# A change to a kernel

A Trainium2 kernel in raw Bass. Each change is traced through the code before it is run; then its result is given, and at the end why.

## The inputs

From the reference program:

~~~python
D_MODEL = 1024
BATCH = 1
SEQ = 512
DEPTH = 2
GRID_W = 64
CTX_LEN = 256
N_MIXERS = 2
N_CONV_LAYERS = (DEPTH + 1) // 2
N_ATTN_LAYERS = DEPTH // 2
CONV_WIDTH = 31
HEAD_DIM = 64
N_HEADS = D_MODEL // HEAD_DIM
N_KV_HEADS = N_HEADS // 4
GQA_GROUP = N_HEADS // N_KV_HEADS
QKV_DIM = (N_HEADS + 2 * N_KV_HEADS) * HEAD_DIM
WINDOW = 128
BLOCK = 128
ROPE_BASE = 10000.0
D_FF = 2816
FFN_CONV_WIDTH = 3
EPS = 1e-6
NEG = -1e30
DEPTH_2 = 1
MIX_WIDTH = D_MODEL
ATTN_HEADS = 6
ATTN_KV_HEADS = 2
ATTN_GROUP = ATTN_HEADS // ATTN_KV_HEADS
ATTN_WIDTH = ATTN_HEADS * HEAD_DIM
ATTN_KV_WIDTH = ATTN_KV_HEADS * HEAD_DIM
BLOCK_Q = 128
N_BUCKETS = 32
MAX_EXACT = N_BUCKETS // 2
MAX_DISTANCE = WINDOW
RWKV_HEADS = 6
RWKV_HEAD_DIM = 64
RWKV_WIDTH = RWKV_HEADS * RWKV_HEAD_DIM
D_DECAY_LORA = 32
D_AAA_LORA = 32
D_MV_LORA = 16
D_GATE_LORA = 64
RWKV_SHIFT_COLS = 3 * RWKV_WIDTH + D_DECAY_LORA + D_AAA_LORA + D_GATE_LORA
MEM_TOKENS = 256
MEM_HEADS = 4
CONV_WIDTH_2 = 3
def setup_inputs(seed=0):
    out = dict(first_inputs(seed))
    for name, value in second_inputs(seed + 1).items():
        if name != "x":
            out[name + "_2"] = value
    return out
def setup_inputs(seed=0):
    import zlib
    import numpy as np
    out = dict(_drawn_inputs(seed))
    spreads = {}
    factors = {'norm1_g': 3.09,
     'conv_b_pw1': 8.0,
     'conv_b_dw': 4.605,
     'conv_ln_g': 2.749,
     'conv_ln_b': 7.936,
     'conv_b_pw2': 4.519,
     'attn_sink': 64.0,
     'ffn_b_dw': 4.151,
     'attn_q_norm_2': 5.678,
     'attn_k_norm_2': 5.225,
     'attn_sinks_2': 41.488,
     'rwkv_w2_2': 8.394,
     'rwkv_k_k_2': 26.946,
     'rwkv_ln_b_2': 33.91,
     'mem_norm_g_2': 6.989,
     'mem_q_norm_2': 8.0,
     'mem_k_norm_2': 8.0,
     'conv_b_2': 11.91,
     'rel_bias_2': 4.381,
     'rwkv_a2_2': 3.026,
     'rwkv_k_a_2': 4.545,
     'rwkv_ln_w_2': 6.387,
     'ffn_norm_g_2': 2.743}
    for name, (base, spread) in spreads.items():
        noise = np.random.default_rng([zlib.crc32(name.encode()), seed]).standard_normal(out[name].shape)
        drawn = base * np.exp(spread * noise) if base else spread * noise
        out[name] = jnp.asarray(drawn.astype(out[name].dtype))
    for name, factor in factors.items():
        out[name] = (out[name] * factor).astype(out[name].dtype)
    return out
~~~

## The kernel

This version passes the check below. Parts that the changes do not touch are left out, as marked.

~~~python
from contextlib import ExitStack
import concourse.bass as bass
from concourse import mybir
import numpy as np
P = 128
D = 1024
KD = D // P
SEQ = 512
CTX = 256
TOK = SEQ + CTX
DFF = 2816
FT = DFF // P
HALF = FT // 2
HD = 64
# ... lines 15 to 20 left out
KAPPA = float(np.exp(-0.5))
NEG = -1e30
F32 = mybir.dt.float32
F32R = mybir.dt.float32r
U32 = mybir.dt.uint32
ALU = mybir.AluOpType
# ... lines 27 to 32 stand in the diff
    ("c", 8), ("c_ctx", 8), ("ada_b", 96), ("norm1_g", 16), ("norm2_g", 16), ("final_g", 8),
    ("conv_b_pw1", 16), ("conv_w_dw", 8 * TAPS), ("conv_b_dw", 8), ("conv_ln_g", 8), ("conv_ln_b", 8),
    ("conv_b_pw2", 8), ("ffn_w_dw", 2 * 3 * 2 * FT), ("ffn_b_dw", 2 * 2 * FT),
    ("mix_norm_g_2", 8), ("mem_norm_g_2", 8), ("ffn_norm_g_2", 8), ("conv_w_2", 3 * 2 * FT),
# ... lines 37 to 68 left out
def constants():
# ... lines 70 to 84 left out
    inv = np.float32(10000.0) ** (-np.arange(n_freq, dtype=np.float32) / np.float32(n_freq))
    pos = np.arange(SEQ)
    row, col = (pos // 64).astype(np.float32), (pos % 64).astype(np.float32)
    ang = np.concatenate([row[None] * inv[:, None], col[None] * inv[:, None]], 0).astype(np.float32)
    cos, sin = np.tile(np.cos(ang), (4, 1)), np.tile(np.sin(ang), (4, 1))
    q, k = np.arange(P)[:, None], np.arange(P)[None]
    before = np.where(k >= q, 0.0, NEG).astype(np.float32)
    after = np.where(k <= q, 0.0, NEG).astype(np.float32)
    first = np.concatenate([rot, low, high, cos, sin, before, after], 1)
    anti = eye[:, ::-1].copy()
# ... lines 95 to 105 stand in the diff
    inside = (dist >= 0) & (dist < 128)
    dd = np.clip(dist, 0, 127)
    large = 16 + (np.log(np.maximum(dd, 1).astype(np.float32) / np.float32(16)) / np.float32(np.log(128 / 16))
                  * np.float32(16)).astype(np.int32)
    bucket = np.where(dd < 16, dd, np.minimum(large, 31))
    hot = np.zeros((P, 384), np.float32)
# ... lines 112 to 115 left out
class Program:
    def __init__(self, nc, ctx, A):
# ... lines 118 to 124 left out
        def at(name, offset, shape, dt=F32):
# ... lines 126 to 153 left out
        self.one = at("one", region(32), [8])
# ... lines 155 to 198 left out
        def nxt(name, shape, dt=F32):
            nonlocal o
            t = at(name, o, shape, dt)
            o += int(np.prod(shape)) * 4
            return t
# ... lines 204 to 229 left out
        self.k2_hi = nxt("k2_hi", [2, SEQ], F32R)
        self.fr2 = nxt("fr2", [2 * P], F32R)
        assert o <= r_g + 2 * 640 * 4
        o = r_g + 2 * 640 * 4
        self.pj_r = at("pj_r", o, [17, SEQ], F32R)
# ... lines 235 to 241 stand in the diff
        self.w0b = nxt("w0b", [384])
        r_av = o
        self.av = nxt("av", [3, SEQ])
        assert o <= r_g + 2 * HALF * TOK * 4, o - r_g
        o = r_av
        self.hot = nxt("hot", [384])
        self.rr = nxt("rr", [384])
        self.relb = nxt("relb", [8])
        self.tz = at("tz", r_s + 13312, [6, 2 * P])
        o = r_s
        self.sig = nxt("sig", [4, 384])
        self.ex = nxt("ex", [3, SEQ])
        self.dd = nxt("dd", [2, SEQ])
        self.hq = nxt("hq", [2, SEQ])
        o = r_s
        self.m4 = nxt("m4", [2, 6, 512])
# ... lines 258 to 265 stand in the diff
        o = r_mkv
        self.x0 = nxt("x0", [384])
# ... lines 268 to 274 stand in the diff
        self.ps = ctx.enter_context(nc.psum_tensor("ps", [P, 4096], F32))
    def sem(self, name, counting=True):
        return self.ctx.enter_context(self.nc.semaphore(name))
    def pair(self, n, lo=0, hi=TOK):
        return self.ps[:, n * 1024 + lo:n * 1024 + hi]
# ... lines 280 to 297 left out
def build_in(nc, ctx, A, out, stop):
    M = Program(nc, ctx, A)
    sem = M.sem
    ident, ones, head1 = M.kb[:, 0:P], M.kb[:, P:2 * P], M.kb[:, 2 * P:3 * P]
# ... lines 302 to 445 left out
    def high(act, name, it, u):
# ... lines 447 to 457 left out
        act.activation(M.w_hi[:, slot, 0:K * P], M.raw[:, slot, 0:K * P], ACT.Copy).then_inc(hi_ready, 1)
# ... lines 459 to 469 left out
    def tile_products(pe, name, u, t0, tn, k):
        K, q0 = ROWS_OF[name], Q0[name]
        slot, pair = (q0 + u) % 2, PW1_PAIR[u] if name == "pw1" else (q0 + u) % 4
        hi, lo = moved(name)
# ... lines 474 to 488 left out
        for n, (t0, tn) in enumerate(segs):
# ... lines 490 to 496 left out
        for step in range(KD + LAG):
# ... lines 498 to 531 left out
    def start_sp(sp):
# ... lines 533 to 551 left out
        sp.dma_start(M.sinks[:, 0:16], A["attn_sink"][0:1, :].to_broadcast([P, 16])).then_inc(s_cst, 16)
        sp.dma_start(M.sinks[:, 16:22], A["attn_sinks_2"][0:1, :].to_broadcast([P, 6])).then_inc(s_cst, 16)
# ... lines 554 to 558 left out
    def ada_first_load(eng, tiles):
        for n in tiles:
            eng.dma_start(M.ada_first[n], ada_src[:, 0, :, n * 256:(n + 1) * 256]).then_inc(s_ada[n], 16)
# ... lines 562 to 617 left out
    def start_act(act):
        for k in range(KD):
            act.wait_ge(start_t, done(k + 1))
            act.activation(M.h[:, k, :], M.pair(k % 3), ACT.Copy).then_inc(start_c, 1)
        for n, bank in enumerate(PRM_BANKS):
# ... lines 623 to 639 left out
        at = mods_at(g) + n % 4 // 2 * P
# ... lines 641 to 660 left out
    def group_act(act, g, layer, column):
# ... lines 662 to 665 left out
        act.activation(rows_, M.ps[:, mods_at(g):mods_at(g) + 256], ACT.Copy).then_inc(mod_rows, 1)
        act.wait_ge(mod_rows, done(g + 1))
        at = layer * 6 * D + column
# ... lines 669 to 750 left out
    def norm_source(eng, name, k):
        if name == "ln":
            eng.wait_ge(cv_cent, done(k + 1))
            return M.cv[:, k, 0:TOK]
        if name == "n10":
            eng.wait_ge(start_c, done(k + 1))
        else:
            eng.wait_ge(h_ready, done(H[NORM_H[name]] - 8 + k + 1))
# ... lines 759 to 767 left out
        for t0, tn in (BOTH if w == TOK else LAT):
# ... lines 769 to 784 left out
    def add_square_dve(dve, name, k):
# ... lines 786 to 791 left out
        dve.tensor_tensor(M.n_t[:, 0, 0:w], M.n_sq[:, k % 2, 0:w], M.n_t[:, 0, 0:w], ALU.add).then_inc(sq_used, 1)
    def early_act(act, stream, m):
        if stream in EARLY and m:
            square_act(act, EARLY[stream], m - 1)
        if stream == "down11":
            if m < KD:
                act.wait_ge(mem_t, done(m + 1))
                act.activation(M.h[:, m, SEQ:TOK], M.pair(m % 4, SEQ, SEQ + CTX), ACT.Copy).then_inc(mem_ready, 1)
# ... lines 800 to 825 left out
    def parts_act(act, X, k):
        t0, t1 = X.cols
# ... lines 828 to 836 left out
        act.activation(X.hi[:, k, :], M.h[:, k, t0:t1], ACT.Identity, scale=X.gain(k), bias=0.0).then_inc(X.high, 1)
        if k >= 2:
            act.wait_ge(X.sum, done(k - 1))
        for n, g in enumerate(X.squares):
            dst = M.n_sq if k else M.n_t
            ins = act.activation(dst[:, n, t0:t1], M.h[:, k, t0:t1], ACT.Square, scale=g(k) if g else 1.0)
        ins.then_inc(X.sq, 1)
    def parts_dve(dve, X, k):
        t0, t1 = X.cols
        dve.wait_ge(X.high, done(k + 1))
        dve.scalar_tensor_tensor(out=X.lo[:, k, :], in0=M.h[:, k, t0:t1], scalar=X.gain(k),
                                 in1=X.hi[:, k, :].bitcast(F32), op0=ALU.mult, op1=ALU.subtract).then_inc(X.x, 1)
# ... lines 849 to 853 left out
        for n in range(len(X.squares)):
            ins = dve.tensor_tensor(M.n_t[:, n, t0:t1], M.n_sq[:, n, t0:t1], M.n_t[:, n, t0:t1], ALU.add)
        ins.then_inc(X.sum, 1)
# ... lines 857 to 883 left out
    def mix_stats_dve(dve):
# ... lines 885 to 887 left out
        dve.tensor_tensor(M.rt0[:, :], odd(3), M.rt0[:, :], ALU.add).then_inc(mix_t, 1)
# ... lines 889 to 901 left out
    def norm_act(act, name):
# ... lines 903 to 915 left out
        for k in range(KD):
# ... lines 917 to 923 left out
            for s, t0, t1 in norm_segs(name):
                scale, shift = scale_of(name, k, s)
                ins = act.activation(dst[:, t0:t1], M.n_t[:, k % 2, t0:t1], fn, scale=scale, bias=shift)
            act.drain()
            act.activation(M.x_hi[:, k, 0:w], M.n_y[:, k % 2, 0:w], ACT.Copy).then_inc(y_ready, 1)
# ... lines 929 to 948 left out
    def prime(eng, sems):
        for s_ in sems:
            eng.drain().then_inc(s_, LEAD)
# ... lines 952 to 984 left out
    M.rows_out_t = rows_out
# ... lines 986 to 990 left out
    DVE_TAPS = TAPS - PE_TAPS
    NEXT_AT = 18
    def pw1_dve(dve):
        q0 = Q0["pw1"]
        cw = COL["conv_w_dw"]
        def gated(j):
            dve.wait_ge(tile_done, done(q0 + 2 * j + 2))
            dve.wait_ge(gate_ready, done(j + 1))
            for t0, t1, at in ((0, SEQ, VLAT), (SEQ, TOK, VCTX)):
                ins = dve.scalar_tensor_tensor(out=M.vp[:, j, at:at + t1 - t0], in0=M.pair(j % 2, t0, t1),
                                               scalar=M.col("conv_b_pw1", j), in1=M.gate[:, j % 2, t0:t1],
                                               op0=ALU.add, op1=ALU.mult)
            ins.then_inc(v_ready, 1)
        dve.wait_ge(zero_ready, done(3))
        gated(0)
        for j in range(8):
            dve.wait_ge(v_ready, done(j + 1))
            dve.wait_ge(pe_taps, done(j + 1))
            for i in range(DVE_TAPS):
# ... lines 1010 to 1012 left out
                for n, (t0, t1, at) in enumerate(((0, SEQ, VLAT), (SEQ, TOK, VCTX))):
# ... lines 1014 to 1016 left out
                    step = 2 * (DVE_TAPS * j + i) + n
                    if i:
                        dve.wait_ge(tap_done, done(step - 1))
# ... lines 1020 to 1051 left out
        for t0, t1, half in ((0, 384, 0), (384, SEQ, 1), (SEQ, TOK, 1)):
# ... lines 1053 to 1055 left out
        for t0, tn in BOTH:
# ... lines 1057 to 1059 left out
    def diag_pool(pool, j):
        if j >= 2:
            pool.wait_ge(pe_taps, done(j - 1))
        for tap in range(PE_TAPS):
            c = COL["conv_w_dw"] + tap * 8 + j
            ins = pool.tensor_scalar(M.diag[j % 2][tap], ident, M.prm[:, c:c + 1], None, ALU.mult)
        ins.then_inc(diag_ready, 1)
    def cv_sum_pool(pool, j):
# ... lines 1068 to 1072 left out
        if j == 1:
            pool.tensor_tensor(M.cv_sum, halves(0), halves(1), ALU.add).then_inc(cv_sum, 1)
            return
        pool.wait_ge(cv_sum, done(j - 1))
        pool.tensor_tensor(M.cv_sum, M.cv_sum, halves(j), ALU.add).then_inc(cv_sum, 1)
# ... lines 1078 to 1086 left out
    def mean_dve(dve):
        pair = Q0["pw2"] % 4
        dve.wait_ge(mu_ready, done(1))
        for k in range(KD):
            dve.scalar_tensor_tensor(out=M.cv[:, k, :], in0=M.pair(pair), scalar=-1.0 / D, in1=M.cv[:, k, :],
                                     op0=ALU.mult, op1=ALU.add).then_inc(cv_cent, 1)
    def pw2_act(act):
        q0 = Q0["pw2"]
        for m in range(8):
            high(act, "pw2", m // 4, m % 4)
            act.wait_ge(tile_done, done(q0 + m + 1))
            for s, (t0, tn) in enumerate(BOTH):
                o = M.pair((q0 + m) % 4, t0, t0 + tn)
                ins = act.activation(o, o, ACT.Identity, scale=M.mods[:, 16 + m, s:s + 1],
                                     bias=M.b2g1[:, s, m:m + 1])
            ins.then_inc(f_res, 1)
            early_act(act, "pw2", m)
        early_act(act, "pw2", 8)
    def pw2_dve(dve):
        q0 = Q0["pw2"]
        for m in range(8):
            dve.wait_ge(f_res, done(m + 1))
            dve.tensor_tensor(M.h[:, m, :], M.pair((q0 + m) % 4), M.h[:, m, :], ALU.add).then_inc(evac, 1)
# ... lines 1110 to 1120 left out
    def up_act(act, b, hf, w):
# ... lines 1122 to 1124 left out
        for it, u in chunks(act, 2 * HALF):
# ... lines 1126 to 1135 left out
            for t, pr, dst in ((0, pa, M.f_a), (1, pb, M.f_b)):
                ins = act.activation(dst[:, slot, 0:w], M.pair(pr, 0, w), ACT.Identity,
                                     scale=ffn_cols(b, zero_tap, t, hf, j), bias=ffn_cols(b, None, t, hf, j))
            ins.then_inc(mid_ready, 1)
# ... lines 1140 to 1143 left out
            act.activation(g_hi[:, bass.ds(j, 1), 0:w], M.pair(pb, 0, w), ACT.Copy).then_inc(ghi_ready, 1)
    def up_dve(dve, b, hf, w):
# ... lines 1146 to 1149 left out
        for it, u in chunks(dve, 2 * HALF):
            if b == 2:
                o = M.pair((q0 + u) % 4, 0, w)
                dve.wait_ge(tile_done, done(q0 + 4 * it + u + 1))
                ins = dve.tensor_tensor(o, o, M.rt[:, :], ALU.mult)
                if u % 2:
                    ins.then_inc(scaled, 1)
# ... lines 1157 to 1162 left out
            for n, tap in enumerate(t for t in range(3) if SHIFTS[b][t]):
# ... lines 1164 to 1166 left out
                for t, pr, dst in ((0, pa, M.f_a), (1, pb, M.f_b)):
                    for t0, t1 in segs:
                        o0, o1 = (t0 - sh, t1) if sh < 0 else (t0, t1 - sh)
                        ins = dve.scalar_tensor_tensor(
# ... lines 1171 to 1173 left out
            ins.then_inc(taps_ready, 1)
# ... lines 1175 to 1239 left out
    def att_pe(pe, X):
# ... lines 1241 to 1248 left out
        def turn(u):
            x = X.units[u]
            pe.wait_ge(att_n, done(X.u0 + u + 1))
            for m, (k0, nk, _) in enumerate(x.parts):
                j = X.piece[u] + m
                if j >= 3:
                    eng, count = X.pieces[j - 3]
# ... lines 1256 to 1285 left out
    def bring_out(eng, copy, X, u, which, turned, brought):
        x, g = X.units[u], X.group_of[u]
        for m, (k0, nk, by) in enumerate(x.parts):
# ... lines 1289 to 1291 left out
            eng.wait_ge(turned, done(X.t0 + j + 1))
            if g >= 2:
                eng.wait_ge(att_o, done(X.g0 + g - 1))
# ... lines 1295 to 1297 left out
    def att_dve(dve, X):
# ... lines 1299 to 1312 left out
        def low(g):
            grp = X.groups[g]
            dve.wait_ge(att_h, done(X.g0 + g + 1))
            dve.tensor_tensor(grp.lo, grp.acc, grp.hi.bitcast(F32), ALU.subtract).then_inc(att_x, 1)
# ... lines 1317 to 1325 left out
    def att_act(act, X):
        n_u = len(X.units)
        def exps(u):
            x, b = X.units[u], u % 4
            act.wait_ge(att_m, done(X.u0 + u + 1))
            if u >= 3:
                act.wait_ge(att_t, done(X.t0 + X.turned[u - 3]))
# ... lines 1333 to 1337 left out
        def high_part(g):
            grp = X.groups[g]
            act.wait_ge(att_o, done(X.g0 + g + 1))
            act.activation(grp.hi, grp.acc, ACT.Copy).then_inc(att_h, 1)
# ... lines 1342 to 1353 left out
    def qkv_act(act):
        q0 = Q0["qkv"]
        def split(n):
            act.wait_ge(q_sum, done(n + 1))
            act.activation(M.q2[0:HD, n, 0, :], rope_ps(n)[0:HD, :], ACT.Copy)
            act.activation(M.q2[HD:P, n, 1, :], rope_ps(n)[HD:P, :], ACT.Copy).then_inc(q_hi, 1)
        for n in range(12):
# ... lines 1361 to 1363 left out
            if n < 8:
                if n >= 4:
                    act.wait_ge(q_sum, done(n - 3))
                act.activation(M.qs[:, n % 4, :], M.pair(pr, 0, SEQ), ACT.Copy).then_inc(evac, 1)
            else:
                dst = (M.k_ if n < 10 else M.v_)[:, n % 2, :]
                act.activation(dst, M.pair(pr), ACT.Copy).then_inc(evac, 1)
# ... lines 1371 to 1403 left out
    def qkv_dve(dve):
# ... lines 1405 to 1410 left out
        for n, x in enumerate(rope_tiles()):
# ... lines 1412 to 1416 left out
            if n < 8:
                dve.tensor_tensor(rope_ps(n), rope_ps(n), M.gate[:, n % 2, 0:SEQ], ALU.add).then_inc(q_sum, 1)
            else:
                dve.tensor_tensor(x, rope_ps(n), M.gate[:, n % 2, 0:SEQ], ALU.add).then_inc(rope_c, 1)
# ... lines 1421 to 1450 left out
    def prep_act(act):
        for g in range(4):
            act.wait_ge(turn_t, done(g + 1 + g // 2))
            act.activation(M.k_hi[:, g, :], M.pair(DUP_PAIR[g]), ACT.Copy).then_inc(turn_c, 1)
# ... lines 1455 to 1463 left out
    def groups1():
        eye_r, ones_r = M.fr[:, 0:P], M.fr[:, P:2 * P]
        before, after = M.fr[:, 2 * P:3 * P], M.fr[:, 3 * P:4 * P]
        out_ = []
        for g in range(4):
            for i in range(4):
                lo, hi = max(i - 1, 0), min(i + 1, 3)
                nb = (hi - lo + 1) * P
                nk = CTX + nb
                heads = []
# ... lines 1474 to 1510 left out
    def wo_dve(dve):
        q0 = Q0["wo"]
        for m in range(8):
            dve.wait_ge(tile_done, done(q0 + m + 1))
            o = M.h[:, m, 0:SEQ]
            dve.scalar_tensor_tensor(out=o, in0=M.pair((q0 + m) % 4, 0, SEQ), scalar=M.mods[:, 48 + 16 + m, 0:1],
                                     in1=o, op0=ALU.mult, op1=ALU.add).then_inc(evac, 1)
# ... lines 1518 to 1520 left out
    class Steps:
        def __init__(self, name, names):
            self.sem, self.names, self.next = sem(name), names, 0
        def after(self, eng, name):
            eng.wait_ge(self.sem, done(self.names.index(name) + 1))
        def mark(self, ins, name):
            assert self.names[self.next] == name, (self.names[self.next], name)
            self.next += 1
            ins.then_inc(self.sem, 1)
# ... lines 1530 to 1583 stand in the diff
        act.wait_ge(g_ready, done(4 * HALF))
        act.dma_start(M.ks[:, :], A["k_second"]).then_inc(s_k2, 16)
        act.dma_start(M.lw[0:32, :], A["rwkv_w2_2"][0]).then_inc(s_k2, 16)
        act.dma_start(M.lw[32:64, :], A["rwkv_a2_2"][0]).then_inc(s_k2, 16)
        act.dma_start(M.lw[64:128, :], A["rwkv_g2_2"][0]).then_inc(s_k2, 16)
        act.dma_start(M.w0b[:, :], A["rwkv_w0_2"][0:1, :].to_broadcast([P, 384])).then_inc(s_k2, 16)
# ... lines 1590 to 1643 left out
        V_S.mark(dve.scalar_tensor_tensor(out=x if i in (3, 6, 7) else odd(r, w), in0=x, scalar=M.col(gain),
                                          in1=odd(r, w), op0=ALU.mult, op1=ALU.mult), f"head{i}")
# ... lines 1646 to 1711 left out
    BIAS_BANK = (0, 1, 3)
    def w_in_act(act):
# ... lines 1714 to 1717 left out
        for p in range(17):
# ... lines 1719 to 1736 left out
            if p == 9:
                T_S.after(act, "mkd")
                for b in (0, 1):
                    ins = act.activation(M.x_hi[:, 2 * b:2 * b + 2, SEQ:TOK], halves(odd(b)), ACT.Copy)
# ... lines 1741 to 1746 left out
            if p == 12:
# ... lines 1748 to 1751 left out
                for g in (0, 1):
                    ins = act.activation(M.k2_hi[:, g, :], odd(g), ACT.Copy)
# ... lines 1754 to 1759 left out
            if p == 15:
                T_S.after(act, "bias")
                for n in range(3):
                    ins = act.activation(M.bias[:, 2 * n:2 * n + 2, :], halves(odd(BIAS_BANK[n])), ACT.Copy,
                                         scale=1.0 / SCALE)
                S_S.mark(ins, "bhi")
    def w_in_dve(dve):
# ... lines 1767 to 1781 left out
        for p in range(17):
# ... lines 1783 to 1801 left out
            if p == 10:
                S_S.after(dve, "mkhi")
                for b in (0, 1):
                    ins = dve.tensor_tensor(M.x_lo[:, 2 * b:2 * b + 2, SEQ:TOK], halves(odd(b)),
# ... lines 1806 to 1810 left out
            if p == 13:
                S_S.after(dve, "khi")
                for g in (0, 1):
                    ins = dve.tensor_tensor(M.k2_lo[g][:, :], odd(g), M.k2_hi[:, g, :].bitcast(F32), ALU.subtract)
                V_S.mark(ins, "klo")
            if p == 16:
                S_S.after(dve, "bhi")
                for n in range(3):
                    ins = dve.scalar_tensor_tensor(out=M.bias_lo[:, 2 * n:2 * n + 2, :], in0=halves(odd(BIAS_BANK[n])),
# ... lines 1820 to 1823 left out
    def groups2():
        out_ = []
        for i in range(4):
            lo = max(i - 1, 0)
            nb = (i - lo + 1) * P
            heads = []
# ... lines 1830 to 1855 left out
        for hh in range(4):
            rows_ = slice(HD * (hh % 2), HD * (hh % 2) + HD)
            heads = []
# ... lines 1859 to 1873 left out
    r_t = [M.pj[:, 5 + c, :] for c in C3]
    k_t = [M.pj[:, 8 + c, :] for c in C3]
# ... lines 1876 to 1878 left out
    kk_t = [M.pj[:, 3, :], M.pj[:, 4, :], M.pj[:, 15, :]]
    a_t = [M.av[:, c, :] for c in C3]
# ... lines 1881 to 1925 left out
    def rw_pre_act(act):
# ... lines 1927 to 1950 left out
        def exps(c):
# ... lines 1952 to 1954 left out
            for n in N4:
# ... lines 1956 to 1959 left out
                ins = act.activation(M.ex[:, 2, t], sums(c)[:, n, 0, :], ACT.Exp, scale=KAPPA, bias=minus)
# ... lines 1961 to 2009 left out
    def by_parity(hh):
        at = (6 + hh % 2) * 512 + (hh // 2) * HD
        return M.ps[:, at:at + HD]
    def bank(b, n=384, at=0):
        return M.ps[:, b * 512 + at:b * 512 + at + n]
    def heads(ap, h=3):
        return ap.rearrange("p (h x) -> p h x", h=h)
    def of_parity(ap, p):
        return ap.rearrange("p (c a x) -> p a c x", c=3, a=2)[:, p, :, :]
    STATE_AT = 256
# ... lines 2020 to 2065 stand in the diff
            if q_ == 0:
                if n:
                    V_S.after(pe, f"yn{n - 1}")
            else:
                S_S.after(pe, f"tok{q_ - 2}{n}" if q_ == 2 else f"yt{n - 1}") if q_ == 2 or n else None
# ... lines 2071 to 2097 stand in the diff
            for c in C3:
                for hh in (2 * c, 2 * c + 1):
                    pe.matmul(place(hh), M.tok[:, 0, hh * HD:(hh + 1) * HD], M.u[:, hh * HD:(hh + 1) * HD],
                              start=True, stop=False, skip_group_check=True)
                for hh in (2 * c, 2 * c + 1):
                    mm = pe.matmul(place(hh), M.tok[:, 1, hh * HD:(hh + 1) * HD], M.tok[:, 2, hh * HD:(hh + 1) * HD],
# ... lines 2104 to 2110 stand in the diff
                    pe.matmul(by_parity(hh), M.m4[:, n % 2, hh, 3 * P:4 * P], M.tok[:, 2, hh * HD:(hh + 1) * HD],
                              start=True, stop=False)
                for hh in (2 * c, 2 * c + 1):
                    mm = pe.matmul(by_parity(hh), M.m4[:, n % 2, hh, P:2 * P], M.u[:, hh * HD:(hh + 1) * HD],
# ... lines 2115 to 2119 left out
        def turned(n):
            V_S.after(pe, f"yn{n}")
            for c in C3:
                mm = pe.transpose(bank(6, P, c * P), M.y[:, c * P:(c + 1) * P], ident)
            T_S.mark(mm, f"yt{n}")
        V_S.after(pe, "ezs")
        for n in N4:
# ... lines 2127 to 2166 stand in the diff
        def turned(n):
            T_S.after(act, f"yt{n}")
            for c in C3:
                ins = act.activation(M.y1[:, c, :], bank(6, P, c * P), ACT.Identity,
                                     scale=M.col("rwkv_ln_w_2", c), bias=M.col("rwkv_ln_b_2", c))
            S_S.mark(ins, f"yt{n}")
        def high_part(n):
            V_S.after(act, f"y3{n}")
            S_S.mark(act.activation(M.x_hi[:, 3:6, n * P:(n + 1) * P], M.y1[:, :, :], ACT.Copy), f"hi{n}")
        def tokens(n, q_):
            T_S.after(act, f"tok{q_}{n}")
# ... lines 2178 to 2202 stand in the diff
            V_S.mark(dve.copy_predicated(M.m4[:, n % 2, hs, :],
                                         k_mask4.bitcast(U32).unsqueeze(1).to_broadcast([P, 3, 512]),
                                         heads(M.ps[:, 1536 * gr:1536 * (gr + 1)])), f"mask{gr}{n}")
            V_S.after(dve, f"mask{gr}{n}")
            V_S.mark(level(dve, n, 0, gr), f"lv0{gr}{n}")
        def inv_start(n, gr):
            hs = slice(3 * gr, 3 * gr + 3)
# ... lines 2210 to 2224 stand in the diff
            return M.gn[:, i, :].unsqueeze(2).to_broadcast([P, 6, HD])
        def state_and_variance(n):
            T_S.after(dve, f"y{n}")
            if n < 3:
                ps_s = M.ps[:, 7 * 512 + STATE_AT:7 * 512 + STATE_AT + 192].rearrange("p (c x) -> p c x", c=3)
                if n:
                    dve.tensor_tensor(M.z[:, :, :], ps_s, M.z[:, :, :], ALU.add)
                    dve.drain()
                for c in C3:
                    src = M.z[:, c, :] if n else ps_s[:, c, :]
                    ins = dve.tensor_scalar(M.z[:, c, :], src, M.cend[:, 3, c, n:n + 1], None, ALU.mult)
# ... lines 2236 to 2249 left out
        def normed(n):
# ... lines 2251 to 2254 left out
        def gated(n):
            S_S.after(dve, f"yt{n}")
            for c in C3:
                b = M.h[:, 2 * c + n // 2, SEQ + (n % 2) * P:SEQ + (n % 2 + 1) * P]
                dve.tensor_tensor(M.y1[:, c, :], M.y1[:, c, :], b, ALU.add)
            dve.drain()
            V_S.mark(dve.tensor_tensor(M.y1[:, :, :], M.y1[:, :, :], M.pj[:, 0:3, n * P:(n + 1) * P], ALU.mult), f"y3{n}")
        def low_part(n):
# ... lines 2263 to 2280 stand in the diff
        q0 = Q0["w_out"]
        def final(m):
            o = M.h[:, m, 0:SEQ]
            dve.scalar_tensor_tensor(out=o, in0=o, scalar=M.col("final_g", m), in1=M.r1[:, :], op0=ALU.mult, op1=ALU.mult)
        final(0)
        for m in range(8):
# ... lines 2287 to 2291 left out
            dve.tensor_tensor(o, M.pair((q0 + m) % 4, 0, SEQ), o, ALU.add).then_inc(evac, 1)
# ... lines 2293 to 2295 left out
    M.n_param_dma = count_param_dmas()
# ... lines 2297 to 2309 left out
    def _(pool):
        prime(pool, [P_S.sem, lo_ready, zero_ready, diag_ready, cv_sum])
# ... lines 2312 to 2319 left out
        pool.wait_ge(start_c, done(3 + KD))
        pool.memset(M.vp[:, :, :], 0.0).then_inc(zero_ready, 1)
        for name in used_streams:
# ... lines 2323 to 2328 stand in the diff
                continue
            if name == "pw1":
                pw1_pool(pool)
# ... lines 2332 to 2342 left out
        for st in order:
# ... lines 2344 to 2380 left out
        for st in order:
# ... lines 2382 to 2428 left out
        for st in order:
# ... lines 2430 to 2483 left out
~~~

## The check

Each version is built for the chip and then run in the instruction-level simulator with its race detector on. The run must end, and the outputs must be finite and agree with the reference within bounds. A version can fail by a data race, a semaphore race, a deadlock, NaN or inf, wrong values, a read of memory that it has not written, or a refusal by the build. The simulator fills memory that was never written with NaN and refuses most reads of bytes that still belong to an earlier tile.

## Change 1, to the kernel above

~~~diff
--- before.py
+++ after.py
@@ -27,6 +27,7 @@
 ACT = mybir.ActivationFunctionType
 AX = mybir.AxisListType
 LEAD = 8
+LEVELS = 6
 def done(n):
     return n + LEAD
 PARAM_ROWS = [
@@ -95,11 +96,13 @@
     s, t = q, k
     strict, upto = (s < t).astype(np.float32), (s <= t).astype(np.float32)
     tri = np.concatenate([upto, strict], 1)
-    mask = np.concatenate([strict, upto, strict, upto], 1)
-    levels = []
-    for e in range(7):
+    sb, tb = s % HD, np.arange(HD)[None]
+    blocks = np.concatenate([(sb < tb).astype(np.float32), np.repeat((s < HD).astype(np.float32), HD, 1)], 1)
+    mask = np.concatenate([blocks, upto, strict, upto], 1)
+    levels = [(sb == tb).astype(np.float32)]
+    for e in range(LEVELS):
         b = 1 << e
-        levels.append(((s // (2 * b) == t // (2 * b)) & (s // b % 2 == 0) & (t // b % 2 == 1)).astype(np.float32))
+        levels.append(((sb // (2 * b) == tb // (2 * b)) & (sb // b % 2 == 0) & (tb // b % 2 == 1)).astype(np.float32))
     second = np.concatenate([low, high, anti, tri, mask] + levels, 1)
     j = np.arange(384)
     dist = 255 - j
@@ -235,7 +238,7 @@
         self.pj = nxt("pj", [17, SEQ])
         r_mkv = o
         self.mkv = nxt("mkv", [4, CTX])
-        self.ks = nxt("ks", [3 * P + 2 * P + 4 * P + 7 * P])
+        self.ks = nxt("ks", [3 * P + 2 * P + 4 * P + 7 * P])[:, 0:9 * P + (LEVELS + 1) * HD]
         r_b = o
         self.bias = nxt("bias", [6, 2 * P], F32R)
         self.lw = nxt("lw", [384])
@@ -258,8 +261,8 @@
         assert o <= r_s + 8 * ln
         behind = [at(f"behind{i}", r_x + i * KD * TOK * 4, [KD, TOK]) for i in (0, 1)]
         self.kg = behind[1][:, 6:8, SEQ:TOK]
-        self.lv, self.mt = (behind[0][:, 0:6, SEQ + i * P:SEQ + (i + 1) * P] for i in (0, 1))
-        self.inv_t = [behind[1][:, 0:6, SEQ + i * P:SEQ + (i + 1) * P] for i in (0, 1)]
+        self.lv, self.mt = (behind[0][:, 0:6, SEQ + i * HD:SEQ + (i + 1) * HD] for i in (0, 1))
+        self.inv_t = [behind[1][:, 0:6, SEQ + i * HD:SEQ + (i + 1) * HD] for i in (0, 1)]
         o = r_b
         self.tok = nxt("tok", [3, 384])
         self.y = nxt("y", [384])
@@ -268,7 +271,7 @@
         self.u = nxt("u", [384])
         self.z = nxt("z", [3, HD])
         o = r_g
-        self.inv = nxt("inv", [6, P])
+        self.inv = nxt("inv", [6, HD])
         self.y1 = nxt("y1", [3, P])
         self.ysq = at("ysq", self.mod_rows_at, [384])
         self.at = at
@@ -1530,54 +1533,55 @@
     N4, C3 = range(4), range(3)
     def tensor_steps(n):
         last = {e: [f"{s}{n - 1}" for s in x] if n else [] for e, x in
-                {-1: ["x0"], 0: ["u"], 1: ["s", "y"], 3: ["yt"]}.items()}
-        own = {3: [f"tok0{n}"], 5: [f"tok1{n}", f"tok2{n}"]}
+                {-1: ["x0a"], 0: ["ua"], 1: ["x0b"], 2: ["ub"], 3: ["s", "y"], 5: ["yt"]}.items()}
         out_ = [f"mat0{n}", f"mat1{n}"] + last[-1] + [f"m00{n}", f"m01{n}"] + last[0]
-        for e in range(1, 7):
-            out_ += [f"mt{e}0{n}", f"mt{e}1{n}"] + last.get(e, []) + own.get(e, [])
+        for e in range(1, LEVELS):
+            out_ += [f"mt{e}0{n}", f"mt{e}1{n}"] + last.get(e, []) + ([f"tok0{n}"] if e == 5 else [])
             out_ += [f"inv{e}0{n}", f"inv{e}1{n}"]
-        return out_
+        return out_ + [f"tok1{n}", f"tok2{n}"]
     def scalar_steps(n):
-        last = {e: [f"{x}{n - 1}"] if n else [] for e, x in {-1: "x0", 0: "u", 2: "sd", 3: "yt", 4: "hi"}.items()}
-        own = {3: [f"tok0{n}"], 5: [f"tok1{n}", f"tok2{n}"]}
+        last = {e: [f"{x}{n - 1}"] if n else [] for e, x in
+                {-1: "x0a", 0: "ua", 1: "x0b", 2: "ub", 4: "sd", 5: "yt", 6: "hi"}.items()}
         out_ = last[-1] + last[0]
-        for e in range(1, 7):
-            out_ += [f"mt{e}0{n}", f"mt{e}1{n}"] + last.get(e, []) + own.get(e, [])
-        return out_
+        for e in range(1, LEVELS):
+            out_ += [f"mt{e}0{n}", f"mt{e}1{n}"] + last.get(e, [])
+        return out_ + [f"tok0{n}", f"tok1{n}", f"tok2{n}"] + last[6]
     def vector_steps(n):
         last = {e: [f"{s}{n - 1}" for s in x] if n else [] for e, x in
-                {1: ["st", "var"], 2: ["yn"], 3: ["y3"], 4: ["lo"]}.items()}
+                {3: ["st", "var"], 4: ["yn"], 5: ["y3"]}.items()}
         out_ = [f"mask0{n}", f"lv00{n}", f"mask1{n}", f"lv01{n}"]
-        for e in range(7):
+        for e in range(LEVELS):
             out_ += [f"inv{e}0{n}", f"inv{e}1{n}"] + last.get(e, [])
+            out_ += [f"lo{n - 2}"] if e == 0 and n >= 2 else []
         return out_
     T_S = Steps("step_t", [f"head{i}" for i in (6, 7, 0, 1, 2, 3, 4, 5)] + ["mkd", "rr", "kd", "vt", "mv", "bias"]
                 + [f"z{n}" for n in N4] + [f"a{c}" for c in C3] + ["kk0", "bonus0"] + [f"g{c}" for c in C3]
                 + ["cum0", "cum1", "cum2", "kk1", "bonus1", "kk2", "bonus2"]
-                + [x for n in N4 for x in tensor_steps(n)] + ["x03", "u3", "y3", "yt3"])
+                + [x for n in N4 for x in tensor_steps(n)] + ["x0a3", "ua3", "x0b3", "ub3", "y3", "yt3"])
     S_S = Steps("step_s", ["fr", "sq6", "rms6", "sq7", "rms7", "sq0", "rms0", "sq1", "rms1", "sq2", "qhi0", "rms2", "sq3",
                            "qhi1", "rms3", "sq4", "qhi2", "os7", "rms4", "sq5", "os8", "rms5", "qhi4", "os9", "qhi5",
                            "mkhi", "os10", "os11", "rr", "os12", "khi", "vt", "os13", "mv", "os14", "os15", "bhi",
                            "os16", "low"]
                 + [f"sig{n}" for n in N4] + [f"a{c}" for c in C3] + ["kk0"] + [f"g{c}" for c in C3]
                 + ["cend0", "exp0", "cend1", "kk1", "exp1", "cend2", "kk2", "exp2", "ez"]
-                + [x for n in N4 for x in scalar_steps(n)] + ["x03", "u3", "sd3", "yt3", "hi3"])
+                + [x for n in N4 for x in scalar_steps(n)] + ["x0a3", "ua3", "x0b3", "ub3", "sd3", "yt3", "hi3"])
     V_S = Steps("step_v", ["fr", "head6", "head7", "head0", "head1", "qlo0", "head2", "qlo1", "head3", "qlo2", "y7", "head4",
                            "y8", "head5", "qlo4", "y9", "qlo5", "y10", "mklo", "y11", "y12", "y13", "klo", "y14",
                            "y15", "y16", "blo"] + [f"z{n}" for n in N4]
                 + ["kk0", "rk0", "kn0", "bonus0", "cend0", "abc0"]
                 + [x for c in (1, 2) for x in (f"cend{c}", f"kk{c}", f"rk{c}", f"kn{c}", f"bonus{c}", f"abc{c}")]
                 + ["ezs"]
-                + [x for n in N4 for x in vector_steps(n)] + ["var3", "yn3", "y33", "lo3"])
-    P_S = Steps("step_p", [f"lv{e}{gr}{n}" for n in N4 for e in range(1, 7) for gr in (0, 1)])
+                + [x for n in N4 for x in vector_steps(n)] + ["lo2", "var3", "yn3", "y33", "lo3"])
+    P_S = Steps("step_p", [f"lv{e}{gr}{n}" for n in N4 for e in range(1, LEVELS) for gr in (0, 1)])
     s_k2 = sem("s_k2", False)
     s_rr = sem("s_rr", False)
     s_tz = sem("s_tz", False)
     k_low, k_high, k_anti = (M.ks[:, i * P:(i + 1) * P] for i in range(3))
     k_tri = M.ks[:, 3 * P:5 * P]
     k_mask4 = M.ks[:, 5 * P:9 * P]
+    k_eye = M.ks[:, 9 * P:9 * P + HD]
     def k_level(e):
-        return M.ks[:, (9 + e) * P:(10 + e) * P]
+        return M.ks[:, 9 * P + (1 + e) * HD:9 * P + (2 + e) * HD]
     rr_dram = nc.dram_tensor("rr_scratch", (6, 384), F32, kind="Internal").ap()
     def tables_act(act):
         act.wait_ge(tile_done, done(Q0["mem_kv"]))
@@ -2020,46 +2024,56 @@
     GROUPS = ((0, range(0, 3)), (1, range(3, 6)))
     def level(eng, n, e, gr):
         hs = slice(3 * gr, 3 * gr + 3)
-        return eng.tensor_tensor(M.lv[:, hs, :], M.m4[:, n % 2, hs, 0:P],
-                                 k_level(e).unsqueeze(1).to_broadcast([P, 3, P]), ALU.mult)
+        return eng.tensor_tensor(M.lv[:, hs, :], M.m4[:, n % 2, hs, 0:HD],
+                                 k_level(e).unsqueeze(1).to_broadcast([P, 3, HD]), ALU.mult)
     def rw_pool(pool):
         for n in N4:
-            for e in range(1, 7):
+            for e in range(1, LEVELS):
                 for gr in (0, 1):
                     if e == 1:
                         V_S.after(pool, f"inv0{gr}{n}")
                     else:
                         T_S.after(pool, f"mt{e - 1}{gr}{n}")
                     P_S.mark(level(pool, n, e, gr), f"lv{e}{gr}{n}")
+    HALVES = (slice(0, HD), slice(HD, P))
     def rw_pe(pe):
         def mats(n, gr, hs):
             if n:
-                V_S.after(pe, f"inv6{gr}{n - 1}")
+                V_S.after(pe, f"inv5{gr}{n - 1}")
             t = slice(n * P, (n + 1) * P)
+            t0, t1 = slice(n * P, n * P + HD), slice(n * P + HD, (n + 1) * P)
             for hh in hs:
                 r, c = head_rows(hh), hh // 2
-                for q_, (lhs, rhs) in enumerate(((a_t, kk_t), (a_t, r_t), (k_t, kk_t), (k_t, r_t))):
+                pe.matmul(bank(hh, P)[HALVES[0], :], a_t[c][r, t0], kk_t[c][r, t], start=True, stop=True)
+                pe.matmul(bank(hh, HD)[HALVES[1], :], a_t[c][r, t1], kk_t[c][r, t1], start=True, stop=True)
+                for q_, (lhs, rhs) in ((1, (a_t, r_t)), (2, (k_t, kk_t)), (3, (k_t, r_t))):
                     mm = pe.matmul(bank(hh, P, q_ * P), lhs[c][r, t], rhs[c][r, t], start=True, stop=True)
             T_S.mark(mm, f"mat{gr}{n}")
         def first_level(n, gr, hs):
             V_S.after(pe, f"lv0{gr}{n}")
             for i, hh in enumerate(hs):
-                mm = pe.transpose(bank(3 * gr, P, i * P), M.lv[:, hh, :], ident)
+                for b in HALVES:
+                    mm = pe.matmul(bank(3 * gr, HD, i * HD)[b, :], M.lv[b, hh, :], ident[b, b], start=True, stop=True)
             T_S.mark(mm, f"m0{gr}{n}")
         def level_times_inv(n, e, gr, hs):
             P_S.after(pe, f"lv{e}{gr}{n}")
             V_S.after(pe, f"inv{e - 1}{gr}{n}")
             for i, hh in enumerate(hs):
-                mm = pe.matmul(bank(3 * gr, P, i * P), M.lv[:, hh, :], M.inv[:, hh, :], start=True, stop=True)
+                for b in HALVES:
+                    mm = pe.matmul(bank(3 * gr, HD, i * HD)[b, :], M.lv[b, hh, :], M.inv[b, hh, :], start=True, stop=True)
             T_S.mark(mm, f"mt{e}{gr}{n}")
         def inv_step(n, e, gr, hs):
             S_S.after(pe, f"mt{e}{gr}{n}")
             inv_t = M.inv_t[n % 2]
-            if e < 6:
+            if e < LEVELS - 1:
                 for i, hh in enumerate(hs):
-                    pe.matmul(bank(3 * gr + 1, P, i * P), inv_t[:, hh, :], M.mt[:, hh, :], start=True, stop=True)
+                    for b in HALVES:
+                        pe.matmul(bank(3 * gr + 1, HD, i * HD)[b, :], inv_t[b, hh, :], M.mt[b, hh, :], start=True,
+                                  stop=True)
             for i, hh in enumerate(hs):
-                mm = pe.matmul(bank(3 * gr + 2, P, i * P), M.mt[:, hh, :], inv_t[:, hh, :], start=True, stop=True)
+                for b in HALVES:
+                    mm = pe.matmul(bank(3 * gr + 2, HD, i * HD)[b, :], M.mt[b, hh, :], inv_t[b, hh, :], start=True,
+                                   stop=True)
             T_S.mark(mm, f"inv{e}{gr}{n}")
         def tokens(n, q_):
             t = slice(n * P, (n + 1) * P)
@@ -2071,27 +2085,36 @@
             for c in C3:
                 mm = pe.transpose(bank((7, 6, 7)[q_], P, c * P), (a_t, k_t, v_t)[q_][c][:, t], ident)
             T_S.mark(mm, f"tok{q_}{n}")
-        def x0(n):
-            S_S.after(pe, f"tok2{n}")
-            if n:
-                V_S.after(pe, f"st{n - 1}")
-            t = slice(n * P, (n + 1) * P)
+        def x0(n, half):
+            b = HALVES[half]
+            if half == 0:
+                S_S.after(pe, f"tok2{n}")
+                if n:
+                    V_S.after(pe, f"st{n - 1}")
+            else:
+                S_S.after(pe, f"ua{n}")
+            t = slice(n * P + half * HD, n * P + half * HD + HD)
             for c in C3:
-                for hh in (2 * c, 2 * c + 1):
-                    mm = pe.matmul(by_parity(hh), M.m4[:, n % 2, hh, 2 * P:3 * P], M.tok[:, 2, hh * HD:(hh + 1) * HD],
-                                   start=True, stop=(n == 0))
-                for hh in (2 * c, 2 * c + 1) if n else ():
+                pair_ = (2 * c, 2 * c + 1)
+                for hh in pair_:
+                    mm = pe.matmul(by_parity(hh)[b, :], M.m4[:, n % 2, hh, 2 * P + half * HD:2 * P + half * HD + HD],
+                                   M.tok[:, 2, hh * HD:(hh + 1) * HD], start=True, stop=(n == 0 and half == 0))
+                for hh in pair_ if n else ():
                     r = head_rows(hh)
-                    mm = pe.matmul(by_parity(hh), kk_t[c][r, t], M.z[r, c, :], start=False, stop=True)
-            T_S.mark(mm, f"x0{n}")
-        def u(n):
-            S_S.after(pe, f"x0{n}")
+                    mm = pe.matmul(by_parity(hh)[b, :], kk_t[c][r, t], M.z[r, c, :], start=False, stop=(half == 0))
+                for hh in pair_ if half else ():
+                    mm = pe.matmul(by_parity(hh)[b, :], M.m4[:, n % 2, hh, HD:P],
+                                   M.u[:, hh * HD:(hh + 1) * HD], start=False, stop=True)
+            T_S.mark(mm, f"x0{'ab'[half]}{n}")
+        def u(n, half):
+            b = HALVES[half]
+            S_S.after(pe, f"x0{'ab'[half]}{n}")
             for hh in H6:
-                mm = pe.matmul(bank(6, HD, hh * HD), M.inv_t[n % 2][:, hh, :], M.x0[:, hh * HD:(hh + 1) * HD],
+                mm = pe.matmul(bank(6, HD, hh * HD)[b, :], M.inv_t[n % 2][b, hh, :], M.x0[b, hh * HD:(hh + 1) * HD],
                                start=True, stop=True)
-            T_S.mark(mm, f"u{n}")
+            T_S.mark(mm, f"u{'ab'[half]}{n}")
         def state(n):
-            S_S.after(pe, f"u{n}")
+            S_S.after(pe, f"ub{n}")
             def place(hh):
                 at = 7 * 512 + STATE_AT + hh // 2 * HD
                 return M.ps[head_rows(hh), at:at + HD]
@@ -2104,7 +2127,7 @@
                                    start=False, stop=True, skip_group_check=True)
             T_S.mark(mm, f"s{n}")
         def y(n):
-            S_S.after(pe, f"u{n}")
+            S_S.after(pe, f"ub{n}")
             t = slice(n * P, (n + 1) * P)
             for c in C3:
                 for hh in (2 * c, 2 * c + 1):
@@ -2127,40 +2150,46 @@
             for gr, hs in GROUPS:
                 mats(n, gr, hs)
             if n:
-                x0(n - 1)
+                x0(n - 1, 0)
             for gr, hs in GROUPS:
                 first_level(n, gr, hs)
             if n:
-                u(n - 1)
-            for e in range(1, 7):
+                u(n - 1, 0)
+            for e in range(1, LEVELS):
                 for gr, hs in GROUPS:
                     level_times_inv(n, e, gr, hs)
                 if n and e == 1:
+                    x0(n - 1, 1)
+                if n and e == 2:
+                    u(n - 1, 1)
+                if n and e == 3:
                     state(n - 1)
                     y(n - 1)
-                if e == 3:
+                if e == 5:
                     if n:
                         turned(n - 1)
                     tokens(n, 0)
-                if e == 5:
-                    tokens(n, 1)
-                    tokens(n, 2)
                 for gr, hs in GROUPS:
                     inv_step(n, e, gr, hs)
-        V_S.after(pe, "inv613")
-        x0(3)
-        u(3)
+            tokens(n, 1)
+            tokens(n, 2)
+        V_S.after(pe, "inv513")
+        for half in (0, 1):
+            x0(3, half)
+            u(3, half)
         y(3)
         turned(3)
     def rw_act(act):
-        def x0(n):
-            T_S.after(act, f"x0{n}")
+        def x0(n, half):
+            b = HALVES[half]
+            T_S.after(act, f"x0{'ab'[half]}{n}")
             for p in (0, 1):
-                ins = act.activation(of_parity(M.x0[:, :], p), heads(bank(6 + p, 192)), ACT.Copy)
-            S_S.mark(ins, f"x0{n}")
-        def u(n):
-            T_S.after(act, f"u{n}")
-            S_S.mark(act.activation(M.u[:, :], bank(6), ACT.Copy), f"u{n}")
+                ins = act.activation(of_parity(M.x0[b, :], p), heads(bank(6 + p, 192)[b, :]), ACT.Copy)
+            S_S.mark(ins, f"x0{'ab'[half]}{n}")
+        def u(n, half):
+            b = HALVES[half]
+            T_S.after(act, f"u{'ab'[half]}{n}")
+            S_S.mark(act.activation(M.u[b, :], bank(6)[b, :], ACT.Copy), f"u{'ab'[half]}{n}")
         def deviation(n):
             V_S.after(act, f"var{n}")
             S_S.mark(act.activation(M.gn[:, 2, :], M.gn[:, 1, :], ACT.Sqrt, scale=1.0 / HD, bias=gn_eps_col), f"sd{n}")
@@ -2178,25 +2207,32 @@
             S_S.mark(act.activation(M.tok[:, q_, :], bank((7, 6, 7)[q_]), ACT.Copy), f"tok{q_}{n}")
         for n in N4:
             if n:
-                x0(n - 1)
-                u(n - 1)
-            for e in range(1, 7):
+                x0(n - 1, 0)
+                u(n - 1, 0)
+            for e in range(1, LEVELS):
                 for gr in (0, 1):
                     T_S.after(act, f"mt{e}{gr}{n}")
-                    S_S.mark(act.activation(M.mt[:, 3 * gr:3 * gr + 3, :], heads(bank(3 * gr)), ACT.Copy),
+                    S_S.mark(act.activation(M.mt[:, 3 * gr:3 * gr + 3, :], heads(bank(3 * gr, 3 * HD)), ACT.Copy),
                              f"mt{e}{gr}{n}")
+                if n and e == 1:
+                    x0(n - 1, 1)
                 if n and e == 2:
+                    u(n - 1, 1)
+                if n and e == 4:
                     deviation(n - 1)
-                if n and e == 3:
+                if n and e == 5:
                     turned(n - 1)
-                if n and e == 4:
-                    high_part(n - 1)
-                for q_ in {3: (0,), 5: (1, 2)}.get(e, ()):
-                    tokens(n, q_)
-        for step in (x0, u, deviation, turned, high_part):
+            for q_ in (0, 1, 2):
+                tokens(n, q_)
+            if n:
+                high_part(n - 1)
+        for half in (0, 1):
+            x0(3, half)
+            u(3, half)
+        for step in (deviation, turned, high_part):
             step(3)
     def rw_dve(dve):
-        eye3 = ident.unsqueeze(1).to_broadcast([P, 3, P])
+        eye3 = k_eye.unsqueeze(1).to_broadcast([P, 3, HD])
         def masked(n, gr):
             hs = slice(3 * gr, 3 * gr + 3)
             T_S.after(dve, f"mat{gr}{n}")
@@ -2210,15 +2246,15 @@
             V_S.after(dve, f"lv0{gr}{n}")
             dve.tensor_tensor(M.inv_t[n % 2][:, hs, :], M.lv[:, hs, :], eye3, ALU.add)
             T_S.after(dve, f"m0{gr}{n}")
-            dve.tensor_tensor(M.inv[:, hs, :], heads(bank(3 * gr)), eye3, ALU.add)
+            dve.tensor_tensor(M.inv[:, hs, :], heads(bank(3 * gr, 3 * HD)), eye3, ALU.add)
             V_S.mark(dve.drain(), f"inv0{gr}{n}")
         def inv_sums(n, e, gr):
             hs = slice(3 * gr, 3 * gr + 3)
             inv, inv_t = M.inv[:, hs, :], M.inv_t[n % 2][:, hs, :]
             T_S.after(dve, f"inv{e}{gr}{n}")
-            if e < 6:
-                dve.tensor_tensor(inv, heads(bank(3 * gr + 1)), inv, ALU.add)
-            dve.tensor_tensor(inv_t, heads(bank(3 * gr + 2)), inv_t, ALU.add)
+            if e < LEVELS - 1:
+                dve.tensor_tensor(inv, heads(bank(3 * gr + 1, 3 * HD)), inv, ALU.add)
+            dve.tensor_tensor(inv_t, heads(bank(3 * gr + 2, 3 * HD)), inv_t, ALU.add)
             V_S.mark(dve.drain(), f"inv{e}{gr}{n}")
         y6, q6 = heads(M.y[:, :], 6), heads(M.ysq[:, :], 6)
         def over_head(i):
@@ -2263,18 +2299,21 @@
             S_S.after(dve, f"hi{n}")
             V_S.mark(dve.tensor_tensor(M.x_lo[:, 3:6, n * P:(n + 1) * P], M.y1[:, :, :],
                                        M.x_hi[:, 3:6, n * P:(n + 1) * P].bitcast(F32), ALU.subtract), f"lo{n}")
-        of_last = {1: state_and_variance, 2: normed, 3: gated, 4: low_part}
+        of_last = {3: state_and_variance, 4: normed, 5: gated}
         dve.wait_ge(zero_ready, done(4))
         for n in N4:
             for gr in (0, 1):
                 masked(n, gr)
             for gr in (0, 1):
                 inv_start(n, gr)
-            for e in range(1, 7):
+            if n >= 2:
+                low_part(n - 2)
+            for e in range(1, LEVELS):
                 for gr in (0, 1):
                     inv_sums(n, e, gr)
                 if n and e in of_last:
                     of_last[e](n - 1)
+        low_part(2)
         for step in (state_and_variance, normed, gated, low_part):
             step(3)
     def w_out_dve(dve):
@@ -2323,6 +2362,7 @@
             if name == "w_out":
                 low_stream(pool, name, 0, 2)
                 V_S.after(pool, "abc2")
+                pool.memset(M.u[:, :], 0.0)
                 pool.memset(M.m4[:, :, :, :], 0.0).then_inc(zero_ready, 1)
                 rw_pool(pool)
                 low_stream(pool, name, 2, 8)
~~~

### Trace

1. The hunks in order.
   - LEVELS = 6.
   - constants: the mask's first block becomes two 64-wide parts; `levels` becomes an eye and six 64-wide levels.
   - `ks` is sliced to 1600 columns.
   - `lv`, `mt`, `inv_t` and `inv` narrow from 128 to 64 columns; `y1` moves down by 1536 bytes.
   - T, S, V and P step lists: x0 and u are split into a and b halves, tok1/tok2 move to the end of a chunk, lo moves to chunk n+2, level 6 goes.
   - `k_eye` and `k_level` get new offsets.
   - PE: `mats` writes block rows, the levels run per 64-partition half, x0/u run per half, with new waits.
   - Act, DVE: same reordering and widths.
   - Pool: a memset of `M.u`.

2. Constants. `second` is 3·128 + 256 + 512 + 7·64 = 1600 columns, and `ks` is cut to 9·128 + 448 = 1600. The mask's first part is (sb < tb) on both row halves; the second is ones on rows 0–63 and zeros on rows 64–127. `k_eye` sits at column 1152, level e at 1152 + 64(1+e), so level 5 ends at 1600. Sizes agree, provided the DRAM shape follows `constants()`; its declaration is left out.

3. Is the algebra intact? A[s,t] is the strict product. `bank(hh, P)[0:64]` receives A[s<64, all t]; `bank(hh, HD)[64:128]` receives A[s≥64, t≥64] in columns 0–63. So columns 0–63 of m4 hold both diagonal blocks, and columns 64–127 of rows 0–63 hold the off-diagonal block. Blocks of 64 need b = 1…32, six levels. Since the first inverse is lv + eye, u solves u = x0 + Aᵀu. The second half adds `M.m4[:, n % 2, hh, HD:P]` times `M.u` before the inverse of block 2, which is forward substitution.

4. Rows 64–127, columns 64–127 of each mats bank are no longer written, yet `copy_predicated` reads the whole 128×512. Is that unwritten memory? For n ≥ 1, levels wrote columns 0–191 of banks 0–5 on both halves. For n = 0, earlier phases copied whole pairs (`M.pair(k % 3)` in `start_act`) over 128 partitions, covering these columns in banks 0–5. The Trainium skill says `first_mm` clears bits and not data. The mask is zero there, so stale values are not copied and m4 keeps the memset zero.

5. `M.u` in x0b of chunk 0: all 128 rows are read, rows 64–127 before any `ub0`. Without a write of their own those bytes still belong to the earlier `mkv`, and zero weights do not excuse such a read. `pool.memset(M.u[:, :], 0.0)` covers it. Its order: the following m4 memset on Pool increments `zero_ready`, DVE waits `done(4)`, and masks, T and S steps lead to x0b. A Pool core does its shares in sequence, so the later completion on all eight implies the earlier. In later chunks rows 64–127 hold the last chunk's finite u.

6. Does that memset hit live `mkv`? u is bytes 1536–3071 of r_mkv, within mkv's 4096. Pool waits "abc2", after DVE's consumption of T steps that follow "mkd" and "mv". Other mkv readers are in left-out lines; x0 and z are overwritten in the same region by the same recurrence.

7. Step orders, by hand for n = 1. PE: mat01, mat11, x0a0, m0, ua0; e1: mt1 twice, x0b0, inv1; e2: mt2, ub0, inv2; e3: mt3, s0, y0, inv3; e4: mt4, inv4; e5: mt5, yt0, tok01, inv5; then tok11, tok21. `tensor_steps(1)` lists the same. Act: x0a0, ua0, mt1, x0b0, mt2, ub0, mt3, mt4, sd0, mt5, yt0, tok0, tok1, tok2, hi0; equal. DVE: masks and lv0, inv0, (lo at n ≥ 2), inv1, inv2, inv3, st0, var0, inv4, yn0, inv5, y30; equal. Tails: T x0a3 ua3 x0b3 ub3 y3 yt3; V lo2, var3, yn3, y33, lo3. No assertion fails.

8. Deadlock? PE at e1 waits S ua0; Act emits it before mt1 and needs only T ua0. At e2, ub0 needs S x0b0, which Act emits after mt11, already issued by PE. At e5, `turned(0)` needs V yn0, from DVE e4, needing S sd0 at Act e4, needing V var0 at DVE e3, needing T y0, issued before inv3. tok1 needs S yt0, and Act gives that before tok0; tok2 needs S tok0. DVE's `low_part(n - 2)` at n = 2 waits hi0, at the end of Act's n = 1, needing y30 from DVE's own n = 1. The chain is acyclic.

9. `y1` lifetime now crosses a chunk. lo(n-2) reads it in chunk n; the next writer is Act's `turned(n-1)`, which waits T yt(n-1), which waits V yn(n-1), counted after lo(n-2). At the tail `low_part(2)` precedes var3 and yn3, so yt3 cannot overwrite early. Ordered.

10. Single buffers. `M.tok` is rewritten by Act after T tok0(n), later than T s, y(n-1). `M.u` rows 0–63 are rewritten after T ua(n), beyond the previous y. Rows 64–127 change after T ub, beyond x0b. `z` changes after T y, beyond x0b. `inv_t[(n+1)%2]` is rewritten after V lv0(n+1), which follows T mat(n+1), beyond ub(n-1). `lv`: Pool waits T mt{e-1}, or V inv0 for e = 1; DVE's next lv0 follows T mat, which waits V inv5.

11. Banks 6 and 7. x0a(n) waits S tok2(n), so Act has read all tok banks and yt(n-1); tokens 0 waited V yn(n-1), so DVE is done with y. ua waits S x0a, x0b waits S ua, ub waits S x0b, y and state wait S ub. Could Act read bank 6 while PE writes it? Each handover has one of these waits.

12. Accumulation. x0b for hh opens with start, adds kk·z if n, then u with stop; the two open groups are in banks 6 and 7. The next c's start clears only finished groups' bits. For half 0 at n = 0, stop is set on the first matmul; at half 1 it is set on the last.

13. Two halves write one bank from row tiles 0 and 64, e.g. `bank(3 * gr, HD, i * HD)[b, :]`. The outputs lie in quadrants 0–1 and 2–3. The Trainium skill measures the collision per bank × quadrant, though a vendor quotation there speaks of the whole bank for row tiles. By the measured rule the pairs are separate. Operands start at 0 or 64 on both sides, legal tile positions.

14. Placement: `lv`/`mt` take columns 512–639 of `behind[0]`, inside the old lv; `inv_t` likewise. `y1` lies in the old `inv` bytes. Nothing grows.

15. Weighing: no printed line yields a fault. The riskiest accesses are x0b's full read of `M.u`, closed by Pool's memset ahead of `zero_ready`, and the partly rewritten mats bank, closed by the zero mask. What remains open is left-out mkv readers and the two-row-tile bank sharing. The version is expected to pass.

Verdict before the run: it passes the check (chance of passing: 83 in 100).

### Result

The version passed the check. It also gave the right result on a Trainium2 chip.

## Why change 1 passed

A near version failed with a data race:

~~~text
PsumBankConflict: PSUM bank conflict (core 0): PE WRITE(ps) and the earlier PE WRITE(ps) both use PSUM bank 7, partitions 0-31, and nothing orders them: the earlier instruction is PE instruction #9679 and engine PE is only synchronized with PE instructions through #9647. PSUM collision: two Tensor Engine matmuls from different row tiles (stationary operands at SBUF partitions 0 and 64, tiling mode 64x64) write the same PSUM bank quadrant (partitions 0-63 and 0-63) without ordering. The PE array runs different row tiles of one tiling mode concurrently; on trn2 this is NRT error 1004 (PSUM_COLLISION) at 4 or more fp32 columns per matmul and silently wrong sums at 1-2 columns.
[cut]
~~~

From that version to this one:

~~~diff
--- before.py
+++ after.py
@@ -2095,16 +2095,15 @@
                 S_S.after(pe, f"ua{n}")
             t = slice(n * P + half * HD, n * P + half * HD + HD)
-            upto = slice(0, HD + half * HD)
             for c in C3:
                 pair_ = (2 * c, 2 * c + 1)
                 for hh in pair_:
-                    mm = pe.matmul(by_parity(hh)[b, :], M.m4[upto, n % 2, hh, 2 * P + half * HD:2 * P + half * HD + HD],
-                                   M.tok[upto, 2, hh * HD:(hh + 1) * HD], start=True, stop=(n == 0 and half == 0))
+                    mm = pe.matmul(by_parity(hh)[b, :], M.m4[:, n % 2, hh, 2 * P + half * HD:2 * P + half * HD + HD],
+                                   M.tok[:, 2, hh * HD:(hh + 1) * HD], start=True, stop=(n == 0 and half == 0))
                 for hh in pair_ if n else ():
                     r = head_rows(hh)
                     mm = pe.matmul(by_parity(hh)[b, :], kk_t[c][r, t], M.z[r, c, :], start=False, stop=(half == 0))
                 for hh in pair_ if half else ():
-                    mm = pe.matmul(by_parity(hh)[b, :], M.m4[HALVES[0], n % 2, hh, HD:P],
-                                   M.u[HALVES[0], hh * HD:(hh + 1) * HD], start=False, stop=True)
+                    mm = pe.matmul(by_parity(hh)[b, :], M.m4[:, n % 2, hh, HD:P],
+                                   M.u[:, hh * HD:(hh + 1) * HD], start=False, stop=True)
             T_S.mark(mm, f"x0{'ab'[half]}{n}")
         def u(n, half):
@@ -2364,4 +2363,5 @@
                 low_stream(pool, name, 0, 2)
                 V_S.after(pool, "abc2")
+                pool.memset(M.u[:, :], 0.0)
                 pool.memset(M.m4[:, :, :, :], 0.0).then_inc(zero_ready, 1)
                 rw_pool(pool)
~~~

The easiest place to break was `x0`, where up to three products (three in half 1 from n of 1 on) accumulate into `by_parity(hh)[b, :]`. For odd `hh` that is bank 7, and `kk_t[c][r, t]` has its 64 stationary rows at partition 64.

The near version cut the neighbours to 64 rows at partition 0: `M.m4[upto, ...]` with `upto` = 0:64 in half 0, and `M.m4[HALVES[0], n % 2, hh, HD:P]` in half 1. Its message reports row tiles 0 and 64, mode 64x64, bank 7, partitions 0-63. That is half 0: the only printed 64x64 products into those partitions of bank 7 are the `upto` product and the `kk_t` product of an odd head (n of 1 or more), though the message does not name the pair. By the code, half 1 has the same conflict on partitions 64-127 (not run).

The deciding rule, in the message and in the PSUM skill page: row tiles of one tiling mode run concurrently and must not write one bank quadrant unordered.

`M.m4[:, ...]` restores 128 stationary rows, so within `x0` bank 7 sees only row tile 64 in that mode and bank 6 only row tile 0. The half 1 products of `u` do write bank 6 from row tile 64, but they wait for the scalar step `x0b`. The extra rows add nothing: the strict mask and the zero part of `blocks` leave m4 zero there. `pool.memset(M.u[:, :], 0.0)` lets chunk 0 read all rows of `M.u` before rows 64-127 get their first u: without it those bytes would still belong to the earlier `mkv`.

The trace in hindsight. Step 13 came nearest, applying the bank × quadrant rule to row tiles 0 and 64, but only where "Two halves write one bank" in the level products, whose outputs lie in different quadrants. Step 12 listed the `x0` group by its start and stop flags and never asked which row tile `kk_t[c][r, t]` uses for an odd head beside the 128-row products, so the real risk was not closed. Step 5 did close the memset's part, and step 4 the zero part of `blocks`; no step checked that the strict mask zeroes the extra rows of half 0. The message's wording, "the same PSUM bank quadrant", and the passing run, whose level products share banks but not quadrants, bear out the per-quadrant reading in step 13. Step 6 rested on left-out `mkv` readers and step 2 on a left-out DRAM declaration; the passing run showed no fault from either.

To carry over. When a change narrows a matmul's contraction to 64 rows, list the row tile of every product that writes the same PSUM bank quadrant; if full 128-row operands are kept instead, check that the added rows have zero weights and finite data written through the tensor that is read.
